# A change to a kernel

A Trainium2 kernel in raw Bass. Each change is traced through the code before it is run; then its result is given, and at the end why.

## The inputs

From the reference program:

~~~python
D_MODEL = 1024
BATCH = 1
SEQ = 512
DEPTH = 1
ROPE_THETA = 10000.0
NORM_EPS = 1e-6
GN_EPS = 1e-5
RET_HEADS = 4
RET_DK = 64
RET_DV = 128
RET_CHUNK = 128
NSA_HEADS = 8
NSA_KV_HEADS = 2
NSA_DK = 64
NSA_GROUP = NSA_HEADS // NSA_KV_HEADS
CMP_BLOCK = 32
CMP_STRIDE = 16
CMP_HID = 256
SLC_BLOCK = 64
SLC_TOPK = 16
SLC_LOCAL = 2
WINDOW = 512
NSA_QBLOCK = 128
SEL_BIG = 1e9
NEG = -1e30
D_RET = RET_HEADS * RET_DV
D_NSA = NSA_HEADS * NSA_DK
D_MIX = D_RET + D_NSA
RET_QK = RET_HEADS * RET_DK
NSA_KV = NSA_KV_HEADS * NSA_DK
NSA_GATES = 3 * NSA_HEADS
SPLITS = [RET_QK, RET_QK, D_RET, D_RET, D_NSA] + [NSA_KV] * 6 + [NSA_GATES]
IN_COLS = sum(SPLITS)
D_FF = 2816
CONV_WIDTH = 3
DEPTH_2 = 2
N_EVEN = (DEPTH_2 + 1) // 2
N_ODD = DEPTH_2 // 2
A_WIDTH = D_MODEL // 2
A_HEADS = 4
A_HEAD_DIM = A_WIDTH // A_HEADS
MLSTM_CHUNK = 128
CONV_WIDTH_2 = 5
B_WIDTH = D_MODEL - A_WIDTH
B_GROUPS = 4
B_GROUP_DIM = B_WIDTH // B_GROUPS
SGU_CHUNK = 128
C_HEADS = 16
C_NOPE = 64
C_V = 64
def setup_inputs(seed=0):
    out = dict(first_inputs(seed))
    for name, value in second_inputs(seed + 1).items():
        if name != "x":
            out[name + "_2"] = value
    return out
def setup_inputs(seed=0):
    import zlib
    import numpy as np
    out = dict(_drawn_inputs(seed))
    spreads = {}
    factors = {'ret_gn_w': 3.466,
     'cmp_k_pos': 25.682,
     'cmp_v_pos': 4.902,
     'norm_mix_post': 2.976,
     'norm_ffn_pre': 3.06,
     'norm_ffn_post': 4.345,
     'ab_norm_2': 5.133,
     'ab_head_g_2': 64.0,
     'ab_v_g_2': 8.0,
     'ab_bs_2': 8.0,
     'c_norm_2': 8.0,
     'c_q_g_2': 8.0,
     'c_kv_g_2': 22.784,
     'ffn_norm_2': 11.411,
     'final_norm_2': 22.54}
    for name, (base, spread) in spreads.items():
        noise = np.random.default_rng([zlib.crc32(name.encode()), seed]).standard_normal(out[name].shape)
        drawn = base * np.exp(spread * noise) if base else spread * noise
        out[name] = __import__('jax').numpy.asarray(drawn.astype(out[name].dtype))
    for name, factor in factors.items():
        out[name] = (out[name] * factor).astype(out[name].dtype)
    return out
~~~

## The kernel

This version passes the check below. Parts that the changes do not touch are left out, as marked.

~~~python
from contextlib import ExitStack
import numpy as np
import concourse.bass as bass
from concourse import mybir
F32 = mybir.dt.float32
F32R = mybir.dt.float32r
BF16 = mybir.dt.bfloat16
I32 = mybir.dt.int32
ACT = mybir.ActivationFunctionType
ALU = mybir.AluOpType
AX = mybir.AxisListType
P = 128
S = 512
NT = S // P
D = 1024
KD = D // P
PANEL = 1024
NEG = -1e30
HALF_SWAP = [*range(16, 32), *range(16)]
RET_Q, RET_K, RET_V, RET_G = 0, 2, 4, 8
CMP_IN, NSA_Q, NSA_K, NSA_V, NSA_GATE = 12, 14, 18, 20, 24
CMP_W1, CMP_W2, OUT1 = 25, 33, 34
FF0 = 42
FF0_CHUNKS = [8, 8, 6]
AB_GATE = FF0 + sum(2 * c + KD for c in FF0_CHUNKS)
AB_QK = AB_GATE + 1
AB_V, AB_O, AB_VB, AB_U = AB_QK + 8, AB_QK + 12, AB_QK + 16, AB_QK + 20
OUT2 = AB_U + 4
FF1 = OUT2 + KD
FF_CHUNKS = 4
C_IN = FF1 + FF_CHUNKS * 16
MLA_V = C_IN + 6
MLA = MLA_V + 2
HEADS = 16
OUT3 = MLA + HEADS
FF2 = OUT3 + KD
PANELS_USED = FF2 + FF_CHUNKS * 16
PANELS = (PANELS_USED + 2 + 3) // 4 * 4
def columns(*parts):
    at, out = 0, {}
    for name, n in parts:
        out[name] = (at, n)
        at += n
    return out, at
SMALL, SMALL_N = columns(
# ... lines 46 to 49 left out
FIRST, FIRST_N = columns(("rope_c", 512), ("rope_s", 512), ("cmp_c", 32), ("cmp_s", 32), ("decay", 2048))
SECOND, SECOND_N = columns(("sgu_b", 512), ("g_v", 512), ("ws_t", 512))
MASKS, MASKS_N = columns(("ident", 128), ("q_k", 128), ("k_q", 128), ("cmp_q_k", 128), ("cmp_k_q", 512))
def plus(v, i, k):
    return v if i is None else i * k + v
NORM_LIST = (
# ... lines 56 to 60 left out
NORM = {}
for _n, (_name, _k, _d, _e) in enumerate(NORM_LIST):
    NORM[_name] = (_n, sum(q[1] for q in NORM_LIST[:_n]), _k, _d, _e)
SPLIT_NORMS = ("mix_pre", "ffn_pre", "ab", "ffn1", "c", "ckv", "cq", "ffn2")
SPLITS_BEFORE = {}
_at = 0
for _name in SPLIT_NORMS:
    SPLITS_BEFORE[_name] = _at
    _at += NORM[_name][2]
def output_of(panel):
    return panel if panel <= CMP_W1 else panel - 2 if panel <= MLA_V else panel - 2 - 2 - HEADS
def attention_memory(sb, c, tag="a"):
    return dict(
        pr=sb("pr" + tag, [P, 4, S], F32, c), shift=sb("shift" + tag, [4, 2, S], F32R, c),
        negm=sb("negm" + tag, [P, 2, 4], F32, c), mx=sb("mx" + tag, [P, 2, 4], F32, c), w4=sb("w4" + tag, [P, 4], F32, c),
        by_token=sb("by_token" + tag, [P, 2, NT, P], F32, c), term=sb("term" + tag, [P, NT, 64], F32, c))
def build(nc, A):
    with ExitStack() as ctx:
        build_in(nc, A, ctx)
def build_in(nc, A, ctx):
    def sb(name, shape, dt, c=ctx):
        return c.enter_context(nc.sbuf_tensor(name, shape, dt))
    def sem(name):
        return ctx.enter_context(nc.semaphore(name))
    x = sb("x", [P, KD, S], F32)
# ... lines 86 to 96 left out
    ps = ctx.enter_context(nc.psum_tensor("ps", [P, 8, S], F32))
    with ExitStack() as c:
        first = sb("first", [P, FIRST_N], F32, c)
        rq_hi, rq_lo = sb("rq_hi", [P, 2, S], F32R, c), sb("rq_lo", [P, 2, S], F32R, c)
        rk_hi, rk_lo = sb("rk_hi", [P, 2, S], F32R, c), sb("rk_lo", [P, 2, S], F32R, c)
# ... lines 102 to 158 left out
    ones = small[:, SMALL["ones"][0]:SMALL["ones"][0] + P]
    ident = small[:, SMALL["ident"][0]:SMALL["ident"][0] + P]
    def col(name, n=0, k=1):
        return small[:, SMALL[name][0] + n:SMALL[name][0] + n + k]
    def mask(name):
        return masks[:, MASKS[name][0]:MASKS[name][0] + MASKS[name][1]]
    def table(t, where, name):
        return t[:, where[name][0]:where[name][0] + where[name][1]]
    raw_in = [sem(f"raw_in{n}") for n in range(4)]
    consts_in, x_in, first_in, second_in, pos_in = (sem(n) for n in (
        "consts_in", "x_in", "first_in", "second_in", "pos_in"))
    w_hi_ready, w_lo_ready, panel_read, tile_out, ev_used = (sem(n) for n in (
        "w_hi_ready", "w_lo_ready", "panel_read", "tile_out", "ev_used"))
    sq_ready, acc_ready, ss_ready, ms_ready, inv_ready, inv_diag, inv_wide, normed, n_hi, n_lo = (sem(n) for n in (
        "sq_ready", "acc_ready", "ss_ready", "ms_ready", "inv_ready", "inv_diag", "inv_wide", "normed", "n_hi", "n_lo"))
    dve_step, pool_set, x_ready, mix_ready = (sem(n) for n in ("dve_step", "pool_set", "x_ready", "mix_ready"))
    cmp_in_ready, cmp_hid_ready, cmp_ready, v_ready = (sem(n) for n in (
        "cmp_in_ready", "cmp_hid_ready", "cmp_ready", "v_ready"))
    turned, turned_high = sem("turned"), sem("turned_high")
    v_copied, q_proj, q_scaled, q_high, q_low, k_proj, k_high, k_low = (sem(n) for n in (
        "v_copied", "q_proj", "q_scaled", "q_high", "q_low", "k_proj", "k_high", "k_low"))
    ret_s, ret_p, ret_pv, ret_o = (sem(n) for n in ("ret_s", "ret_p", "ret_pv", "ret_o"))
    mx_ready, mx_done, negm_ready, negm_turned, shift_ready, s_ready, exp_done, pv_done = (sem(n) for n in (
        "mx_ready", "mx_done", "negm_ready", "negm_turned", "shift_ready", "s_ready", "exp_done", "pv_done"))
    o_used = sem("o_used")
    conv_done, gelu_done, hid_ready, hid_hi_ready, hid_lo_ready = (sem(n) for n in (
        "conv_done", "gelu_done", "hid_ready", "hid_hi_ready", "hid_lo_ready"))
    gate_raw, gate_abs, gate_exp, gate_ln, scan_sum, scan_floor, floor_exp, a_ready, a_turned, a_col = (sem(n) for n in (
        "gate_raw", "gate_abs", "gate_exp", "gate_ln", "scan_sum", "scan_floor", "floor_exp", "a_ready", "a_turned",
        "a_col"))
    vb_ms, vb_inv, sgu_ready, sgu_read, qk_conv, qk_silu = (sem(n) for n in (
        "vb_ms", "vb_inv", "sgu_ready", "sgu_read", "qk_conv", "qk_silu"))
    row_wide, row_out, ml_s, ml_diag, ml_decay, ml_p, ml_pv, ml_read, ml_o = (sem(n) for n in (
        "row_wide", "row_out", "ml_s", "ml_diag", "ml_decay", "ml_p", "ml_pv", "ml_read", "ml_o"))
    ang_ready, trig_ready = sem("ang_ready"), sem("trig_ready")
    stored = sem("stored")
    units = []
    for t in range(4):
        for half in range(2):
            for s in range(3):
# ... lines 199 to 202 left out
                units.append(dict(q=(nq_hi[r, t, :], nq_lo[r, t, :]), k=k, v=v, half=half, scale=0.125, at=at1, s=s, t=t,
                                  kind="cmp" if s == 0 else "causal", tiles=1 if s == 0 else NT, gate=s * 8 + half * 4 + t,
                                  pair=t, last=half == 1 and s == 2))
    NSA_UNITS = len(units)
    for u in range(HEADS):
# ... lines 208 to 213 left out
    MIX_BEFORE = [4 + p if p < 4 else 16 + p - 4 for p in range(12)]
# ... lines 215 to 226 left out
    X_WRITES = {}
    def down_tile(pe, dense, panel, i, tiles, hidden, c):
        dense(panel, i, moving=(hid_hi, hid_lo), tiles=tiles,
              **({} if hidden is None else dict(ready=hid_lo_ready, base=plus(hidden, c, 8))))
    def down(pe, dense, panel, tiles, hidden):
        for k in range(KD):
            down_tile(pe, dense, panel + k, None, tiles, hidden if k == 0 else None, None)
    block = ctx.enter_context(nc.Block())
    @block.sync
    def _(sp):
        for n in range(4):
            sp.dma_start(raw[:, n, :], A["panels"][n]).then_inc(raw_in[n], 16)
        with sp.Fori(1, PANELS // 4) as i:
            for n in range(4):
                sp.wait_ge(w_lo_ready, i * 4 + (n - 3))
                sp.dma_start(raw[:, n, :], A["panels"][i * 4 + n]).then_inc(raw_in[n], 16)
        first_norm = NORM["final"][1]
        for k in range(KD):
            sp.wait_ge(normed, first_norm + k + 1)
            sp.dma_start(A["out"][k], y[:, k, :]).then_inc(stored, 16)
        sp.wait_ge(stored, 16 * KD)
# ... lines 248 to 257 left out
        def inverse_root(name):
            n = NORM[name][0]
            pool.wait_ge(ms_ready, n + 1)
            nc.gpsimd.tensor_tensor(r4[:, 1, :], r4[:, 0, :], col("minus_half", 0, 4), ALU.pow).then_inc(inv_ready, 1)
# ... lines 262 to 274 left out
    def _(pe):
        def product(out, a, b, start, stop):
            nc.tensor.matmul(out, a[0], b[0], start=start, stop=False)
            nc.tensor.matmul(out, a[0], b[1], start=False, stop=False)
            return nc.tensor.matmul(out, a[1], b[0], start=False, stop=stop)
        def w(panel, a, b):
            return w_hi[:, panel % 2, a:b], w_lo[:, panel % 2, a:b]
        def dense(panel, i=None, moving=(h_hi, h_lo), tiles=KD, ready=None, base=0, most=None):
            o = output_of(panel)
            pe.wait_ge(w_lo_ready, plus(panel + 1, i, 4))
            if o >= 4:
                pe.wait_ge(tile_out, plus(o - 3, i, 4))
            for k in range(tiles):
                if ready is not None:
                    pe.wait_ge(ready, base + k + 1 if most is None else min(base + k + 1, most))
                last = product(ps[:, o % 4, :], w(panel, k * P, (k + 1) * P), (moving[0][:, k, :], moving[1][:, k, :]),
                               k == 0, k == tiles - 1)
            last.then_inc(panel_read, 1)
        def token_major(panel, width):
            o = output_of(panel)
            pe.wait_ge(tile_out, o)
            for c in range(4):
                pe.wait_ge(w_lo_ready, panel + c + 1)
                for kk in range(2):
                    for t in range(NT):
                        kt = 2 * c + kk
                        at = slice(t * P, (t + 1) * P)
                        last = product(ps[:, (o + t) % 4, 0:width], (h_hi[:, kt, at], h_lo[:, kt, at]),
                                       w(panel + c, kk * 512, kk * 512 + width), kt == 0, kt == KD - 1)
                last.then_inc(panel_read, 1)
        def norm(name):
            n, before, tiles, width, _ = NORM[name]
            pe.wait_ge(acc_ready, before + tiles)
            for t in range(NT):
                last = nc.tensor.matmul(ps[:, 6, t:t + 1], tmp[:, 2, t * P:(t + 1) * P], ones[:, 0:1], start=True, stop=True)
            last.then_inc(ss_ready, 1)
            pe.wait_ge(inv_diag, n + 1)
            if before:
                pe.wait_ge(normed, before)
            nc.tensor.matmul(ps[:, 7, :], ones, tmp[:, 3, :], start=True, stop=True).then_inc(inv_wide, 1)
        def maxima(u, tiles=range(NT)):
            n, (q, _), (k, _) = u["n"], u["q"], u["k"]
            if u["kind"] == "cmp":
                if n:
                    pe.wait_ge(mx_done, 4 * n)
                for t in range(NT):
                    out = ps[:, 2, t * 32:(t + 1) * 32]
                    nc.tensor.matmul(out, mask("ident"), mask("cmp_q_k")[:, t * 32:(t + 1) * 32], start=True, stop=False)
                    last = nc.tensor.matmul(out, q[:, t * P:(t + 1) * P], k[:, 0:32], start=False, stop=True)
                last.then_inc(mx_ready, 4)
                return
            for t in tiles:
                keys = (t + 1) * P if u["kind"] == "causal" else S
                out = ps[:, 2 + t % 2, :]
                if 4 * n + t >= 2:
                    pe.wait_ge(mx_done, 4 * n + t - 1)
                last = nc.tensor.matmul(out[:, 0:keys], q[:, t * P:(t + 1) * P], k[:, 0:keys], start=True,
                                        stop=u["kind"] != "causal")
                if u["kind"] == "causal":
                    last = nc.tensor.matmul(out[:, keys - P:keys], mask("ident"), mask("q_k"), start=False, stop=True)
                last.then_inc(mx_ready, 1)
        def turn(u):
            n = u["n"]
            pe.wait_ge(negm_ready, n + 1)
            if n:
                pe.wait_ge(shift_ready, n)
            if n >= 2:
                pe.wait_ge(o_used, n - 1)
            nc.tensor.matmul(ps[0:4, 6 + n % 2, 384:512], u["at"]["negm"][:, n % 2, :], ident, start=True,
                             stop=True).then_inc(negm_turned, 1)
        def scores(u, kt):
            n, m = u["n"], u["first"] + kt
            a = kt * P if u["kind"] == "causal" else 0
            out = ps[:, 4 + m % 2, :]
            pe.wait_ge(shift_ready, n + 1)
            if m >= 2:
                pe.wait_ge(exp_done, m - 1)
            nc.tensor.matmul(out[:, a:S], ones_r[:, :], u["at"]["shift"][:, n % 2, a:S], start=True, stop=False)
            if u["kind"] == "causal":
                nc.tensor.matmul(out[:, a:a + P], mask("ident"), mask("k_q"), start=False, stop=False)
            if u["kind"] == "cmp":
                nc.tensor.matmul(out[:, :], mask("ident"), mask("cmp_k_q"), start=False, stop=False)
            k = (u["k"][0][:, kt * P:(kt + 1) * P], u["k"][1][:, kt * P:(kt + 1) * P])
            product(out[:, a:S], k, (u["q"][0][:, a:S], u["q"][1][:, a:S]), False, True).then_inc(s_ready, 1)
        def values(u, kt):
            n, m = u["n"], u["first"] + kt
            pe.wait_ge(exp_done, m + 1)
            if kt == 0 and n >= 2:
                pe.wait_ge(o_used, n - 1)
            for t in range(kt if u["kind"] == "causal" else 0, NT):
                last = nc.tensor.matmul(ps[:, 6 + n % 2, t * 65:(t + 1) * 65], u["at"]["pr"][:, m % 4, t * P:(t + 1) * P],
                                        u["v"](kt), start=kt == 0 and t == 0, stop=kt == u["tiles"] - 1,
                                        skip_group_check=True)
            last.then_inc(pv_done, 1)
        def turn_pair(u):
            pe.wait_ge(o_used, u["n"] + 1)
            if u["k_mix"] % 8:
                pe.wait_ge(mix_ready, MIX_BEFORE[u["pair"]])
            for t in range(NT):
                last = nc.tensor.transpose(ps[:, 1, t * P:(t + 1) * P], u["at"]["by_token"][:, u["pair"] % 2, t, :], ident)
            last.then_inc(turned, 1)
        pe.wait_ge(consts_in, 32)
        pe.wait_ge(x_in, 16)
# ... lines 378 to 386 left out
        pe.wait_ge(tile_out, o - 3)
        for t in range(NT):
            for k in range(KD):
                at = slice(t * P, (t + 1) * P)
# ... lines 391 to 419 left out
        for h in range(4):
            r = slice(64 * (h % 2), 64 * (h % 2) + 64)
            def ret_values(m, kt):
                pe.wait_ge(ret_p, m + 1)
                nc.tensor.matmul(ps[:, h % 2, kt * P:S], rv[:, kt, h * P:(h + 1) * P], at1["pr"][:, m % 4, kt * P:S],
                                 start=kt == 0, stop=kt == NT - 1).then_inc(ret_pv, 1)
            if h >= 2:
                pe.wait_ge(ret_o, h - 1)
            for kt in range(NT):
                m = 4 * h + kt
                if m >= 2:
                    pe.wait_ge(ret_p, m - 1)
                at = slice(kt * P, (kt + 1) * P)
                product(ps[:, 4 + m % 2, kt * P:S], (rk_hi[r, h // 2, at], rk_lo[r, h // 2, at]),
                        (rq_hi[r, h // 2, kt * P:S], rq_lo[r, h // 2, kt * P:S]), True, True).then_inc(ret_s, 1)
                if kt:
                    ret_values(m - 1, kt - 1)
# ... lines 437 to 441 left out
        pe.wait_ge(cmp_ready, 3)
        nsa = units[:NSA_UNITS]
        pe.wait_ge(mix_ready, 4)
        maxima(nsa[0])
        maxima(nsa[1])
        turn(nsa[0])
        for n, u in enumerate(nsa):
            ahead = nsa[n + 2] if n + 2 < NSA_UNITS else None
            apart = ahead is not None and ahead["kind"] != "cmp"
            scores(u, 0)
            if u["tiles"] > 1:
                scores(u, 1)
            if ahead is not None:
                maxima(ahead, range(0, 1))
            values(u, 0)
            if apart:
                maxima(ahead, range(1, 2))
            if n + 1 < NSA_UNITS:
                turn(nsa[n + 1])
            if n and nsa[n - 1]["last"]:
                turn_pair(nsa[n - 1])
            if u["tiles"] > 1:
                scores(u, 2)
                values(u, 1)
            if apart:
                maxima(ahead, range(2, 3))
            if u["tiles"] > 1:
                scores(u, 3)
                values(u, 2)
            if apart:
                maxima(ahead, range(3, 4))
            if u["tiles"] > 1:
                values(u, 3)
        turn_pair(nsa[-1])
        def dense_run(panel, count, **first):
            for j in range(4):
                dense(panel + j, **(first if j == 0 else {}))
            if count > 4:
                with pe.Fori(1, count // 4) as i:
                    for j in range(4):
                        dense(panel + j, i)
        dense_run(OUT1, KD, ready=mix_ready, base=0)
        norm("mix_post")
        norm("ffn_pre")
        panel, hidden = FF0, 0
        for c, tiles in enumerate(FF0_CHUNKS):
# ... lines 488 to 495 left out
        for panel in range(AB_QK, AB_V):
            dense(panel)
        for t in range(NT):
            if t == 0:
                pe.wait_ge(a_ready, 1)
            last = nc.tensor.matmul(ps[:, 6, t * 64:(t + 1) * 64], la[:, t * P:(t + 1) * P], ident[0:64, 0:64],
                                    start=True, stop=True)
        last.then_inc(a_turned, 1)
# ... lines 504 to 518 left out
        def row(n, h, d, src):
            if n:
                pe.wait_ge(row_out, n)
            nc.tensor.matmul(ps[:, 7, :], ident[0:64, 32 * d + h:32 * d + h + 1].to_broadcast([64, P]), src[:, :],
                             start=True, stop=True).then_inc(row_wide, 1)
        for h in range(4):
            if h:
# ... lines 526 to 531 left out
            def ml_values(m, kt, d, order):
                pe.wait_ge(ml_p, 8 * h + m + 1)
                a, b = (kt * P, S) if d == 0 else (0, (kt + 1) * P)
                begins, ends = kt == (0 if d == 0 else 3), kt == 2
                wt = weights[:, m % 4, a:b]
                nc.tensor.matmul(ps[:, 2 * d, a:b], av[:, kt, h * P:(h + 1) * P], wt, start=begins, stop=ends)
                nc.tensor.matmul(ps[:, 2 * d + 1, a:b], ones, wt, start=begins, stop=ends).then_inc(ml_pv, 1)
            def ml_scores(n, kt):
                if 4 * h + n >= 2:
                    pe.wait_ge(ml_p, 8 * h + 2 * n - 2)
                at = slice(kt * P, (kt + 1) * P)
                product(ps[:, 4 + n % 2, :], (aq_hi[:, 4 + h, at], aq_lo[:, 4 + h, at]), (aq_hi[:, h, :], aq_lo[:, h, :]),
                        True, True).then_inc(ml_s, 1)
            ml_scores(0, 0)
            ml_scores(1, 3)
# ... lines 547 to 559 left out
        def feed_forward(panel, base, hidden, name):
            norm(name)
            dense_run(panel, 8, ready=n_lo, base=SPLITS_BEFORE[name])
            down(pe, dense, panel + 8, 8, hidden)
            with pe.Fori(0, FF_CHUNKS - 1) as c:
                with pe.Fori(0, 2) as j:
                    for n in range(4):
                        dense(panel + 16 + n, c * 4 + j)
                for k in range(4):
                    down_tile(pe, dense, panel + 24 + k, c * 4, 8, hidden + 8 if k == 0 else None, c)
                for k in range(4):
                    down_tile(pe, dense, panel + 28 + k, c * 4, 8, None, None)
# ... lines 572 to 592 left out
        def project_q(n):
            pe.wait_ge(w_lo_ready, MLA + n + 1)
            if n:
                pe.wait_ge(k_low, n)
            for k in range(3):
                last = product(ps[:, 0, :], w(MLA + n, k * P, (k + 1) * P), (cq_hi[:, k, :], cq_lo[:, k, :]), k == 0, k == 2)
            last.then_inc(q_proj, 1)
        def project_k(n):
            pe.wait_ge(q_scaled, n + 1)
            for k in range(2):
                a = 384 + k * P
                last = product(ps[0:64, 0, :], w(MLA + n, a, a + 64), (cq_hi[:, 3 + k, :], cq_lo[:, 3 + k, :]), k == 0, k == 1)
            last.then_inc(panel_read, 1)
        mla = units[NSA_UNITS:]
        project_q(0)
        project_k(0)
        project_q(1)
        project_k(1)
        pe.wait_ge(k_low, 1)
        maxima(mla[0])
        turn(mla[0])
        for n, u in enumerate(mla):
            more = n + 1 < HEADS
            scores(u, 0)
            scores(u, 1)
            if more:
                pe.wait_ge(k_low, n + 2)
                maxima(mla[n + 1], range(0, 2))
            values(u, 0)
            scores(u, 2)
            if more:
                maxima(mla[n + 1], range(2, 4))
            values(u, 1)
            scores(u, 3)
            if n + 2 < HEADS:
                project_q(n + 2)
            values(u, 2)
            if more:
                turn(mla[n + 1])
            if n and mla[n - 1]["last"]:
                turn_pair(mla[n - 1])
            if n + 2 < HEADS:
                project_k(n + 2)
            values(u, 3)
        turn_pair(mla[-1])
        dense_run(OUT3, KD, ready=mix_ready, base=16)
        feed_forward(FF2, 0, sum(FF0_CHUNKS) + 8 * FF_CHUNKS, "ffn2")
        norm("final")
    @block.scalar
    def _(act):
        def split(panel, i=None):
            act.wait_ge(raw_in[panel % 4], plus(16 * (panel // 4 + 1), i, 16))
            if panel >= 2:
                act.wait_ge(panel_read, plus(panel - 1, i, 4))
            nc.scalar.activation(w_hi[:, panel % 2, :], raw[:, panel % 4, :], ACT.Copy).then_inc(w_hi_ready, 1)
        def out(o, func, read, i=None, cols=S, bias=0.0, n=1):
            act.wait_ge(panel_read, plus(read, i, 4))
            if o >= 4:
                act.wait_ge(ev_used, plus(o - 3, i, 4))
            nc.scalar.activation(ev[:, o % 4, 0:cols], ps[:, o % 4, 0:cols], func, bias=bias).then_inc(tile_out, n)
        def step(panel, func=ACT.Copy, i=None, **more):
            act.wait_ge(panel_read, plus(panel + 1, i, 4))
            split(panel + 2, i)
            out(output_of(panel), func, panel + 1, i, **more)
        def token_major(panel, func, cols):
            for c in range(4):
                split(panel + c + 2)
            for t in range(NT):
                out(output_of(panel) + t, func, panel + 4, cols=cols)
        def step_run(panel, count, func=ACT.Copy):
            with act.Fori(0, count // 4) as i:
                for j in range(4):
                    step(panel + j, func, i)
        def squares(name, ready, value):
            _, before, tiles, _, _ = NORM[name]
            act.wait_ge(ready, value)
            for k in range(tiles):
                m = before + k
                if m >= 2:
                    act.wait_ge(acc_ready, m - 1)
                nc.scalar.activation(tmp[:, m % 2, :], norm_source[name][:, k, :], ACT.Square).then_inc(sq_ready, 1)
        def highs(name):
            _, before, tiles, _, _ = NORM[name]
            for k in range(tiles):
                act.wait_ge(normed, before + k + 1)
                nc.scalar.activation(norm_split[name][0][:, k, :], tmp[:, (before + k) % 2, :], ACT.Copy).then_inc(n_hi, 1)
        act.dma_start(small[:], A["small"]).then_inc(consts_in, 16)
        act.dma_start(masks[:], A["masks"]).then_inc(consts_in, 16)
        act.dma_start(x[:], A["x"].rearrange("k p s -> p k s")).then_inc(x_in, 16)
        act.dma_start(first[:], A["first"]).then_inc(first_in, 16)
        split(0)
        split(1)
# ... lines 685 to 691 left out
        for panel in range(CMP_IN, NSA_V):
            step(panel)
        token_major(NSA_V, ACT.Copy, 256)
        step(NSA_GATE, ACT.Sigmoid, cols=P)
        for kv in range(2):
# ... lines 697 to 701 left out
        split(CMP_W2 + 2)
        out(CMP_W1 + 4, ACT.Copy, CMP_W2 + 1, cols=62)
        out(CMP_W1 + 5, ACT.Copy, CMP_W2 + 1, cols=64)
        out(CMP_W1 + 6, ACT.Copy, CMP_W2 + 1, cols=64)
        for h in range(4):
            act.wait_ge(ret_pv, 4 * (h + 1))
            if h >= 2:
                act.wait_ge(normed, NORM[f"ret{h - 2}"][1] + 1)
            nc.scalar.activation(ret_out[:, h % 2, :], ps[:, h % 2, :], ACT.Copy).then_inc(ret_o, 1)
            squares(f"ret{h}", ret_o, h + 1)
        def weights_of(u, kt):
            m = u["first"] + kt
            a = kt * P if u["kind"] == "causal" else 0
            act.wait_ge(s_ready, m + 1)
            if m >= 4:
                act.wait_ge(pv_done, m - 3)
            nc.scalar.activation(u["at"]["pr"][:, m % 4, a:S], ps[:, 4 + m % 2, a:S], ACT.Exp,
                                 scale=u["scale"]).then_inc(exp_done, 1)
        def pair_high(u):
            act.wait_ge(turned, u["pair"] + 1)
            nc.scalar.activation(h_hi[:, u["k_mix"], :], ps[:, 1, :], ACT.Copy).then_inc(turned_high, 1)
        act.wait_ge(normed, NORM["ret3"][1] + 1)
        nsa = units[:NSA_UNITS]
        for n, u in enumerate(nsa):
            for kt in range(u["tiles"]):
                weights_of(u, kt)
                if kt == 0 and n and nsa[n - 1]["last"]:
                    pair_high(nsa[n - 1])
        pair_high(nsa[-1])
        step_run(OUT1, KD)
        squares("mix_post", ev_used, FF0_O)
        squares("ffn_pre", x_ready, KD)
        highs("ffn_pre")
        def hidden_high(k, slot, ready, value):
            act.wait_ge(ready, value)
            nc.scalar.activation(hid_hi[:, k, :], hid_f[:, slot, :], ACT.Copy).then_inc(hid_hi_ready, 1)
        panel, hidden = FF0, 0
        for tiles in FF0_CHUNKS:
            def pair(j, i=None, skip=False):
                a = panel + 2 * j
                step(a, i=i)
                step(a + 1, i=i)
                act.wait_ge(ev_used, plus(output_of(a) + 1, i, 4))
                if hidden + j or i is not None:
                    act.wait_ge(hid_ready, plus(hidden + j, i, 2))
                nc.scalar.activation(act_t[:], conv_t[:, 0, :], ACT.Gelu_apprx_tanh).then_inc(gelu_done, 1)
                if not skip:
                    hidden_high(plus(j - 1, i, 2), (j - 1) % 2, hid_ready, plus(hidden + j, i, 2))
            pair(0, skip=True)
            pair(1)
            with act.Fori(1, tiles // 2) as i:
# ... lines 753 to 783 left out
        for h in range(4):
            if h:
                act.wait_ge(ml_read, 2 * h)
            for n in range(4):
                act.wait_ge(row_wide, 4 * h + n + 1)
                nc.scalar.activation(rows[:, n, :], ps[:, 7, :], ACT.Copy).then_inc(row_out, 1)
            for n, kt in enumerate((0, 3, 1, 2)):
                for d in range(2):
# ... lines 792 to 803 left out
        def feed_forward(panel, name):
            squares(name, ev_used, output_of(panel))
            highs(name)
            def chunk(c):
                o = output_of(panel)
                def tile(k, i, skip=False):
                    step(panel + k, ACT.Relu, i)
                    if not skip:
                        hidden_high(k - 1, (k - 1) % 2, ev_used, plus(o + k, i, 4))
                i = None if c is None else c * 4
                for k in range(8):
                    tile(k, i, k == 0)
                hidden_high(7, 1, ev_used, plus(o + 8, i, 4))
                for k in range(8):
                    step(panel + 8 + k, ACT.Copy, i)
            with act.Fori(0, FF_CHUNKS) as c:
                chunk(c)
# ... lines 821 to 834 left out
        for j in range(8):
            t, half = j % 4, j // 4
            act.wait_ge(*((v_ready, j + 1) if j < 7 else (panel_read, MLA)))
            nc.scalar.activation(mla_v[:, t, 8 * half:8 * half + 8, 0:64], ps[:, j % 4, :].rearrange("p (h d) -> p h d", h=8),
                                 ACT.Copy).then_inc(v_copied, 1)
        def q_of(n):
            act.wait_ge(q_scaled, n + 1)
            nc.scalar.activation(qf_hi[:, n % 2, :], q_f[:, :], ACT.Copy).then_inc(q_high, 1)
        def k_of(n):
            act.wait_ge(panel_read, MLA + n + 1)
            nc.scalar.activation(kf_hi[0:64, n % 2, :], ps[0:64, 0, :], ACT.Copy).then_inc(k_high, 1)
            split(MLA + n + 2)
        mla = units[NSA_UNITS:]
        split(MLA)
        split(MLA + 1)
        for n in range(2):
            q_of(n)
            k_of(n)
        for n, u in enumerate(mla):
            for kt in range(4):
                weights_of(u, kt)
            if n + 2 < HEADS:
                q_of(n + 2)
            if n and mla[n - 1]["last"]:
                pair_high(mla[n - 1])
            if n + 2 < HEADS:
                k_of(n + 2)
        pair_high(mla[-1])
        step_run(OUT3, KD)
        feed_forward(FF2, "ffn2")
        squares("final", ev_used, output_of(PANELS_USED))
    @block.vector
    def _(dve):
        V = nc.vector
        so_far, loop = {}, {"i": None, "each": {}}
        def signal(ins, s, n=1, wait=True):
            so_far[s] = so_far.get(s, 0) + n
            ins.then_inc(s, n)
            if wait:
                dve.wait_ge(s, plus(so_far[s], loop["i"], loop["each"].get(s, 0)))
        def link(ins):
            signal(ins, dve_step)
        def enter(i, each, first=0):
            for s, k in each.items():
                so_far[s] = so_far.get(s, 0) - k * first
            loop["i"], loop["each"], loop["start"], loop["first"] = i, each, dict(so_far), first
        def leave(turns):
            for s, k in loop["each"].items():
                assert so_far.get(s, 0) - loop["start"].get(s, 0) == k, s
                so_far[s] += k * (turns - 1 + loop["first"])
            loop["i"], loop["each"] = None, {}
        def low(panel, i=None):
            dve.wait_ge(w_hi_ready, plus(panel + 1, i, 4))
            signal(V.tensor_tensor(w_lo[:, panel % 2, :], raw[:, panel % 4, :], w_hi[:, panel % 2, :].bitcast(F32),
                            ALU.subtract), w_lo_ready, wait=False)
        def take(panel, i=None, extra=0):
            low(panel + 2, i)
            o = output_of(panel)
            dve.wait_ge(tile_out, plus(o + 1, i, 4))
            return ev[:, o % 4, :]
        def take_four(panel):
            for c in range(4):
                low(panel + c + 2)
            for t in range(NT):
                dve.wait_ge(tile_out, output_of(panel) + t + 1)
                yield t, ev[:, (output_of(panel) + t) % 4, :]
        def used(ins):
            signal(ins, ev_used)
        def parts(hi, lo, src):
            link(V.tensor_copy(hi, src))
            return V.tensor_tensor(lo, src, hi.bitcast(F32), ALU.subtract)
        def wide(t4, n=P):
            return t4.unsqueeze(2).to_broadcast([t4.shape[0], 4, n])
        def fours(t):
            return t.rearrange("p (a b) -> p a b", a=4)
        def rope(src, dst, c, s, swapped):
            link(V.stream_shuffle(swapped, src, HALF_SWAP))
            link(V.tensor_tensor(swapped, swapped, s, ALU.mult))
            link(V.tensor_tensor(dst, src, c, ALU.mult))
            link(V.tensor_tensor(dst, dst, swapped, ALU.add))
# ... lines 915 to 930 left out
        def scaled(name, k, gain, out=None):
            m = NORM[name][1] + k
            out = tmp[:, m % 2, :] if out is None else out
            signal(V.scalar_tensor_tensor(out, norm_source[name][:, k, :], gain, ps[:, 7, :], ALU.mult, ALU.mult), normed)
# ... lines 935 to 939 left out
            def lower(k):
                dve.wait_ge(n_hi, at + k + 1)
                signal(V.tensor_tensor(lo[:, k, :], tmp[:, (before + k) % 2, :], hi[:, k, :].bitcast(F32), ALU.subtract), n_lo)
# ... lines 943 to 949 left out
        def norm_add(name):
            inverse(name)
            _, before, tiles, _, _ = NORM[name]
            for k in range(tiles):
                scaled(name, k, col(norm_gain[name], k))
                dve.wait_ge(normed, before + k + 1)
                signal(V.tensor_tensor(x[:, k, :], x[:, k, :], tmp[:, (before + k) % 2, :], ALU.add), x_ready)
        def norm_head(name, gain, gate, k):
            inverse(name)
            before = NORM[name][1]
            t = tmp[:, before % 2, :]
            scaled(name, 0, gain)
            dve.wait_ge(normed, before + 1)
            link(V.tensor_tensor(t, t, gate, ALU.mult))
            signal(parts(h_hi[:, k, :], h_lo[:, k, :], t), mix_ready)
        def take_run(panel, n, each):
            with dve.Fori(0, n // 4) as i:
                enter(i, {ev_used: 4, w_lo_ready: 4})
                for j in range(4):
                    each(j, i, take(panel + j, i))
                leave(n // 4)
# ... lines 971 to 977 left out
        def rope_parts(src, hi, lo):
            rope(src, tmp[:, 2, :], c64, s64, tmp[:, 3, :])
            used(parts(hi, lo, tmp[:, 2, :]))
# ... lines 981 to 1054 left out
                signal(V.tensor_tensor(at1["pr"][:, m % 4, kt * P:S], ps[:, 4 + m % 2, kt * P:S],
                                decay[:, 512 * h:512 * h + S - kt * P], ALU.mult), ret_p)
            if h:
                norm_head(f"ret{h - 1}", col("gn", h - 1), rg[:, h - 1, :], h - 1)
        norm_head("ret3", col("gn", 3), rg[:, 3, :], 3)
        def largest(u, tiles=range(NT)):
            n, at = u["n"], u["at"]
            if u["kind"] == "cmp":
                if tiles.start == 0:
                    dve.wait_ge(mx_ready, 4 * n + 4)
                    signal(V.tensor_reduce(at["mx"][:, n % 2, :], ps[:, 2, 0:P].rearrange("p (a b) -> p a b", a=4), AX.X,
                                           ALU.max), mx_done, 4, wait=False)
            else:
                for t in tiles:
                    keys = (t + 1) * P if u["kind"] == "causal" else S
                    dve.wait_ge(mx_ready, 4 * n + t + 1)
                    signal(V.tensor_reduce(at["mx"][:, n % 2, t:t + 1], ps[:, 2 + t % 2, 0:keys], AX.X, ALU.max), mx_done,
                           wait=False)
            if tiles.stop < NT:
                return
            dve.wait_ge(mx_done, 4 * n + 4)
            signal(V.tensor_scalar(at["negm"][:, n % 2, :], at["mx"][:, n % 2, :], -1e20, -1.0, ALU.max, ALU.mult), negm_ready,
                   wait=False)
        def shift_of(u):
            n = u["n"]
            dve.wait_ge(negm_turned, n + 1)
            signal(V.tensor_tensor(fours(u["at"]["shift"][:, n % 2, :]),
                                   ps[0:4, 6 + n % 2, 384:512].unsqueeze(1).to_broadcast([4, 4, P]),
                                   ident[0:4, 0:4].unsqueeze(2).to_broadcast([4, 4, P]), ALU.mult), shift_ready, wait=False)
        def result(u):
            n, at = u["n"], u["at"]
            dve.wait_ge(pv_done, u["first"] + u["tiles"])
            if u["pair"] % 4 >= 2 and u["half"] == 0 and u["s"] == 0:
                dve.wait_ge(turned, u["pair"] - 1)
            by = ps[:, 6 + n % 2, 0:NT * 65].rearrange("p (t d) -> p t d", t=NT)
            w4 = at["w4"][:].unsqueeze(2)
            if u["gate"] is None:
                link(V.reciprocal(w4, by[:, :, 64:65]))
            else:
                link(V.tensor_scalar(w4, by[:, :, 64:65], 1e-30, None, ALU.max))
                link(V.reciprocal(at["w4"][:], at["w4"][:]))
                link(V.tensor_tensor(at["w4"][:], at["w4"][:], gates[:, :, u["gate"]], ALU.mult))
            total = at["by_token"][:, u["pair"] % 2, :, 64 * u["half"]:64 * u["half"] + 64]
            if u["s"] == 0:
                signal(V.tensor_tensor(total, by[:, :, 0:64], wide(at["w4"][:], 64), ALU.mult), o_used)
            else:
                link(V.tensor_tensor(at["term"][:], by[:, :, 0:64], wide(at["w4"][:], 64), ALU.mult))
                signal(V.tensor_tensor(total, total, at["term"][:], ALU.add), o_used)
        def pair_low(u):
            dve.wait_ge(turned_high, u["pair"] + 1)
            k = u["k_mix"]
            signal(V.tensor_tensor(h_lo[:, k, :], ps[:, 1, :], h_hi[:, k, :].bitcast(F32), ALU.subtract), mix_ready, wait=False)
        nsa = units[:NSA_UNITS]
        largest(nsa[0])
        largest(nsa[1])
        shift_of(nsa[0])
        for n, u in enumerate(nsa):
            if n:
                result(nsa[n - 1])
            if n + 2 < NSA_UNITS:
                largest(nsa[n + 2], range(0, 2))
# ... lines 1116 to 1129 left out
        def hidden_low(k, slot, value):
            dve.wait_ge(hid_hi_ready, value)
            signal(V.tensor_tensor(hid_lo[:, k, :], hid_f[:, slot, :], hid_hi[:, k, :].bitcast(F32), ALU.subtract), hid_lo_ready)
        panel, hidden = FF0, 0
        for c, tiles in enumerate(FF0_CHUNKS):
# ... lines 1135 to 1139 left out
                    def tap(n):
                        at = plus(conv0 + (2 * q + side) * 3 + n, i, 12)
                        return small[:, at:at + 1] if i is None else small[:, bass.ds(at, 1)]
# ... lines 1143 to 1159 left out
            def gather(j, i, src):
                k = plus(j, i, 4)
                if c == 0:
                    used(V.tensor_copy(y[:, k, :], src))
                else:
                    used(V.tensor_tensor(y[:, k, :], y[:, k, :], src, ALU.add))
# ... lines 1166 to 1182 left out
        def scan_all(op):
            for n in range(9):
                a, b = n % 2, 1 - n % 2
                V.tensor_tensor(scan[0:32, b, mid], scan[0:32, a, mid], scan[0:32, a, 256 - 2 ** n:768 - 2 ** n], op)
                link(V.tensor_tensor(scan[32:64, b, mid], scan[32:64, a, mid], scan[32:64, a, 256 + 2 ** n:768 + 2 ** n], op))
# ... lines 1188 to 1201 left out
            def tap(k):
                return small[:, conv1 + 5 * n + k:conv1 + 5 * n + k + 1]
            def add_tap(k, a, b):
                return V.scalar_tensor_tensor(t[:, a:b], src[:, a + k - 2:b + k - 2], tap(k), t[:, a:b], ALU.mult, ALU.add)
# ... lines 1206 to 1228 left out
        def gt_u(g):
            return gt[:, g, :] if g < 3 else qk_f[:, 0, :]
# ... lines 1231 to 1268 left out
        def feed_forward(panel, name, hidden):
            norm_split_of(name)
            o = output_of(panel)
            with dve.Fori(0, FF_CHUNKS) as c:
                enter(c, {ev_used: 16, w_lo_ready: 16, hid_lo_ready: 8})
                i = c * 4
                for k in range(8):
                    src = take(panel + k, i)
                    used(V.tensor_tensor(hid_f[:, k % 2, :], src, src, ALU.mult))
                    if k:
                        hidden_low(k - 1, (k - 1) % 2, plus(hidden + k, c, 8))
                hidden_low(7, 1, plus(hidden + 8, c, 8))
                for k in range(8):
                    src = take(panel + 8 + k, i)
                    used(V.tensor_tensor(x[:, k, :], x[:, k, :], src, ALU.add))
                leave(FF_CHUNKS)
        def add_to_x(j, i, src):
            used(V.tensor_tensor(x[:, plus(j, i, 4), :], x[:, plus(j, i, 4), :], src, ALU.add))
# ... lines 1287 to 1293 left out
        TWO_PI, MAGIC = 2 * np.pi, 1.5 * 2.0 ** 23
# ... lines 1295 to 1326 left out
        def q_scale(n):
            dve.wait_ge(q_proj, n + 1)
            if n:
                dve.wait_ge(q_low, n)
            signal(V.tensor_tensor(q_f[:, :], ps[:, 0, :], q_turn[:, :], ALU.mult), q_scaled, wait=False)
        def q_lower(n):
            dve.wait_ge(q_high, n + 1)
            signal(V.tensor_tensor(qf_lo[:, n % 2, :], q_f[:, :], qf_hi[:, n % 2, :].bitcast(F32), ALU.subtract), q_low,
                   wait=False)
        def k_lower(n):
            dve.wait_ge(k_high, n + 1)
            dve.wait_ge(q_low, n + 1)
            signal(V.tensor_tensor(kf_lo[0:64, n % 2, :], ps[0:64, 0, :], kf_hi[0:64, n % 2, :].bitcast(F32), ALU.subtract),
                   k_low, wait=False)
            low(MLA + n + 2)
        mla = units[NSA_UNITS:]
# ... lines 1343 to 1375 left out
def swapped_order():
    return np.concatenate([np.arange(0, 16), np.arange(32, 48), np.arange(16, 32), np.arange(48, 64)])
def by_feature(w, cols):
    cols = np.asarray(cols)
    out = np.zeros((len(cols) // P, P, PANEL), np.float32)
    for n in range(len(cols) // P):
        c = cols[n * P:(n + 1) * P]
        block = np.zeros((w.shape[0], P), np.float32)
        block[:, c >= 0] = w[:, c[c >= 0]]
        kt = w.shape[0] // P
        out[n, :, :kt * P] = block.reshape(kt, P, P).transpose(1, 0, 2).reshape(P, kt * P)
    return out
def by_token(w, width):
    out = np.zeros((4, P, 2, 512), np.float32)
    out[:, :, :, :width] = w.reshape(4, 2, P, width).transpose(0, 2, 1, 3)
    return out.reshape(4, P, PANEL)
# ... lines 1392 to 1416 left out
    def down(w, at, tiles):
        part = w[at * P:(at + tiles) * P]
        return by_feature(part, np.arange(D))
    up, dn = a["ffn_w_up"][0], a["ffn_w_down"][0]
    half, at = up.shape[1] // 2, 0
    for tiles in FF0_CHUNKS:
# ... lines 1423 to 1432 left out
    def feed_forward(n):
        for c in range(FF_CHUNKS):
            out.append(by_feature(a["ffn_w1_2"][n], np.arange(c * 1024, (c + 1) * 1024)))
            out.append(down(a["ffn_w2_2"][n], c * 8, 8))
# ... lines 1437 to 1441 left out
    mla = np.zeros((HEADS, P, PANEL), np.float32)
# ... lines 1443 to 1455 left out
def lay_small(a):
    out = np.zeros((P, SMALL_N), np.float32)
    def put(name, value):
        at, n = SMALL[name]
        out[:, at:at + n] = value
    def columns_of(v):
        return np.asarray(v).reshape(-1, P).T
# ... lines 1463 to 1476 left out
    at = SMALL["gate_b"][0]
# ... lines 1478 to 1480 left out
    put("freq", np.tile(freq, 8)[:, None])
    put("rope_sign", np.tile(np.repeat([-1.0, 1.0], 16), 4)[:, None])
    put("minus_half", -0.5)
    return out
def rope_tables(positions):
    inv = 1.0 / (np.float32(10000.0) ** (np.arange(0, 64, 2, dtype=np.float32) / np.float32(64)))
    ang = (positions.astype(np.float32)[:, None] * inv.astype(np.float32)[None, :]).astype(np.float64)
    p = np.arange(P)
    f = p % 16 + 16 * (p // 32 % 2)
    sign = np.where(p % 32 < 16, -1.0, 1.0)
    return np.cos(ang)[:, f].T, np.sin(ang)[:, f].T * sign[:, None]
def lay_first():
    out = np.zeros((P, FIRST_N), np.float32)
    def put(name, value):
        at = FIRST[name][0]
        out[:, at:at + value.shape[1]] = value
# ... lines 1497 to 1507 left out
def lay_second(a):
    out = np.zeros((P, SECOND_N), np.float32)
    out[:, 0:512] = a["ab_bs_2"][0].reshape(1, 512)
    out[:, 512:1024] = a["ab_v_g_2"][0][None, :]
    out[:, 1024:] = a["ab_ws_2"][0].transpose(2, 0, 1).reshape(P, 512)
    return out
def lay_masks(dtype):
    out = np.zeros((P, MASKS_N), np.float32)
    def put(name, value):
        out[:, MASKS[name][0]:MASKS[name][0] + value.shape[1]] = value
# ... lines 1518 to 1527 left out
def kernel(**inputs):
# ... lines 1529 to 1538 left out
    dram = {name[3:]: nc.dram_tensor(name, v.shape, mybir.dt.from_np(v.dtype), kind="ExternalInput").ap()
            for name, v in arrays.items()}
    dram["out"] = nc.dram_tensor("out_0", (KD, P, S), F32, kind="ExternalOutput").ap()
# ... lines 1542 to 1545 left out
~~~

## The check

Each version is built for the chip and then run in the instruction-level simulator with its race detector on. The run must end, and the outputs must be finite and agree with the reference within bounds. A version can fail by a data race, a semaphore race, a deadlock, NaN or inf, wrong values, a read of memory that it has not written, or a refusal by the build. The simulator fills memory that was never written with NaN and refuses most reads of bytes that still belong to an earlier tile. The race detector takes semaphore waits and drains, with what follows from them, as order. Queue order serves between TensorE's matmuls and transposes, except in the row-tile case below; on another engine it does not order a compute instruction's write after an earlier compute instruction's read, whatever the distance. It also counts as data races, when nothing orders them, two engines on one PSUM bank and 32-partition quadrant, reads included; two matmuls from different row tiles of one tiling mode into one bank and quadrant; and two Pool instructions in which different Q7 cores both read or both write the same 16 partitions, the cores being counted from each operand's start partition. A wait on an engine's compute instruction covers its earlier compute instructions. Most reads of SBUF or PSUM bytes last written under another tensor's name are refused, padding included.

## Change 1, to the kernel above

~~~diff
--- before.py
+++ after.py
@@ -73,7 +73,7 @@
     return dict(
         pr=sb("pr" + tag, [P, 4, S], F32, c), shift=sb("shift" + tag, [4, 2, S], F32R, c),
         negm=sb("negm" + tag, [P, 2, 4], F32, c), mx=sb("mx" + tag, [P, 2, 4], F32, c), w4=sb("w4" + tag, [P, 4], F32, c),
-        by_token=sb("by_token" + tag, [P, 2, NT, P], F32, c), term=sb("term" + tag, [P, NT, 64], F32, c))
+        osb=sb("osb" + tag, [65, 2, S], F32, c), by_token=sb("by_token" + tag, [P, 2, NT, P], F32, c), term=sb("term" + tag, [P, NT, 64], F32, c))
 def build(nc, A):
     with ExitStack() as ctx:
         build_in(nc, A, ctx)
@@ -180,7 +180,7 @@
     ret_s, ret_p, ret_pv, ret_o = (sem(n) for n in ("ret_s", "ret_p", "ret_pv", "ret_o"))
     mx_ready, mx_done, negm_ready, negm_turned, shift_ready, s_ready, exp_done, pv_done = (sem(n) for n in (
         "mx_ready", "mx_done", "negm_ready", "negm_turned", "shift_ready", "s_ready", "exp_done", "pv_done"))
-    o_used = sem("o_used")
+    o_used, o_out, o_turned = sem("o_used"), sem("o_out"), sem("o_turned")
     conv_done, gelu_done, hid_ready, hid_hi_ready, hid_lo_ready = (sem(n) for n in (
         "conv_done", "gelu_done", "hid_ready", "hid_hi_ready", "hid_lo_ready"))
     gate_raw, gate_abs, gate_exp, gate_ln, scan_sum, scan_floor, floor_exp, a_ready, a_turned, a_col = (sem(n) for n in (
@@ -340,7 +340,7 @@
                 pe.wait_ge(shift_ready, n)
             if n >= 2:
                 pe.wait_ge(o_used, n - 1)
-            nc.tensor.matmul(ps[0:4, 6 + n % 2, 384:512], u["at"]["negm"][:, n % 2, :], ident, start=True,
+            nc.tensor.matmul(ps[0:4, 7, 384:512], u["at"]["negm"][:, n % 2, :], ident, start=True,
                              stop=True).then_inc(negm_turned, 1)
         def scores(u, kt):
             n, m = u["n"], u["first"] + kt
@@ -358,14 +358,21 @@
             product(out[:, a:S], k, (u["q"][0][:, a:S], u["q"][1][:, a:S]), False, True).then_inc(s_ready, 1)
         def values(u, kt):
             n, m = u["n"], u["first"] + kt
+            a = kt * P if u["kind"] == "causal" else 0
             pe.wait_ge(exp_done, m + 1)
-            if kt == 0 and n >= 2:
-                pe.wait_ge(o_used, n - 1)
-            for t in range(kt if u["kind"] == "causal" else 0, NT):
-                last = nc.tensor.matmul(ps[:, 6 + n % 2, t * 65:(t + 1) * 65], u["at"]["pr"][:, m % 4, t * P:(t + 1) * P],
-                                        u["v"](kt), start=kt == 0 and t == 0, stop=kt == u["tiles"] - 1,
-                                        skip_group_check=True)
-            last.then_inc(pv_done, 1)
+            if kt == 0 and n:
+                pe.wait_ge(o_out, n)
+            nc.tensor.matmul(ps[0:65, 6, a:S], u["v"](kt), u["at"]["pr"][:, m % 4, a:S], start=kt == 0,
+                             stop=kt == u["tiles"] - 1).then_inc(pv_done, 1)
+        def turn_result(u):
+            n = u["n"]
+            pe.wait_ge(o_out, n + 1)
+            if n:
+                pe.wait_ge(o_used, n)
+            for t in range(NT):
+                last = nc.tensor.transpose(ps[:, 7, t * 65:(t + 1) * 65], u["at"]["osb"][:, n % 2, t * P:(t + 1) * P],
+                                           ident[0:65, 0:65])
+            last.then_inc(o_turned, 1)
         def turn_pair(u):
             pe.wait_ge(o_used, u["n"] + 1)
             if u["k_mix"] % 8:
@@ -451,6 +458,8 @@
             scores(u, 0)
             if u["tiles"] > 1:
                 scores(u, 1)
+            if n:
+                turn_result(nsa[n - 1])
             if ahead is not None:
                 maxima(ahead, range(0, 1))
             values(u, 0)
@@ -472,6 +481,7 @@
                 maxima(ahead, range(3, 4))
             if u["tiles"] > 1:
                 values(u, 3)
+        turn_result(nsa[-1])
         turn_pair(nsa[-1])
         def dense_run(panel, count, **first):
             for j in range(4):
@@ -615,6 +625,8 @@
             more = n + 1 < HEADS
             scores(u, 0)
             scores(u, 1)
+            if n:
+                turn_result(mla[n - 1])
             if more:
                 pe.wait_ge(k_low, n + 2)
                 maxima(mla[n + 1], range(0, 2))
@@ -634,6 +646,7 @@
             if n + 2 < HEADS:
                 project_k(n + 2)
             values(u, 3)
+        turn_result(mla[-1])
         turn_pair(mla[-1])
         dense_run(OUT3, KD, ready=mix_ready, base=16)
         feed_forward(FF2, 0, sum(FF0_CHUNKS) + 8 * FF_CHUNKS, "ffn2")
@@ -717,6 +730,12 @@
                 act.wait_ge(pv_done, m - 3)
             nc.scalar.activation(u["at"]["pr"][:, m % 4, a:S], ps[:, 4 + m % 2, a:S], ACT.Exp,
                                  scale=u["scale"]).then_inc(exp_done, 1)
+        def result_of(u):
+            n = u["n"]
+            act.wait_ge(pv_done, u["first"] + u["tiles"])
+            if n >= 2:
+                act.wait_ge(o_turned, n - 1)
+            nc.scalar.activation(u["at"]["osb"][:, n % 2, :], ps[0:65, 6, :], ACT.Copy).then_inc(o_out, 1)
         def pair_high(u):
             act.wait_ge(turned, u["pair"] + 1)
             nc.scalar.activation(h_hi[:, u["k_mix"], :], ps[:, 1, :], ACT.Copy).then_inc(turned_high, 1)
@@ -725,8 +744,11 @@
         for n, u in enumerate(nsa):
             for kt in range(u["tiles"]):
                 weights_of(u, kt)
+                if kt == 0 and n:
+                    result_of(nsa[n - 1])
                 if kt == 0 and n and nsa[n - 1]["last"]:
                     pair_high(nsa[n - 1])
+        result_of(nsa[-1])
         pair_high(nsa[-1])
         step_run(OUT1, KD)
         squares("mix_post", ev_used, FF0_O)
@@ -853,12 +875,15 @@
         for n, u in enumerate(mla):
             for kt in range(4):
                 weights_of(u, kt)
+                if kt == 0 and n:
+                    result_of(mla[n - 1])
             if n + 2 < HEADS:
                 q_of(n + 2)
             if n and mla[n - 1]["last"]:
                 pair_high(mla[n - 1])
             if n + 2 < HEADS:
                 k_of(n + 2)
+        result_of(mla[-1])
         pair_high(mla[-1])
         step_run(OUT3, KD)
         feed_forward(FF2, "ffn2")
@@ -1079,14 +1104,14 @@
             n = u["n"]
             dve.wait_ge(negm_turned, n + 1)
             signal(V.tensor_tensor(fours(u["at"]["shift"][:, n % 2, :]),
-                                   ps[0:4, 6 + n % 2, 384:512].unsqueeze(1).to_broadcast([4, 4, P]),
+                                   ps[0:4, 7, 384:512].unsqueeze(1).to_broadcast([4, 4, P]),
                                    ident[0:4, 0:4].unsqueeze(2).to_broadcast([4, 4, P]), ALU.mult), shift_ready, wait=False)
         def result(u):
             n, at = u["n"], u["at"]
-            dve.wait_ge(pv_done, u["first"] + u["tiles"])
+            dve.wait_ge(o_turned, n + 1)
             if u["pair"] % 4 >= 2 and u["half"] == 0 and u["s"] == 0:
                 dve.wait_ge(turned, u["pair"] - 1)
-            by = ps[:, 6 + n % 2, 0:NT * 65].rearrange("p (t d) -> p t d", t=NT)
+            by = ps[:, 7, 0:NT * 65].rearrange("p (t d) -> p t d", t=NT)
             w4 = at["w4"][:].unsqueeze(2)
             if u["gate"] is None:
                 link(V.reciprocal(w4, by[:, :, 64:65]))
~~~

### Trace

1. Hunks in order.
- `attention_memory` gains `osb`, [65, 2, 512] F32: 2·512·4 = 4096 bytes per partition, placed before `by_token` and `term`.
- New semaphores `o_out` and `o_turned`.
- `turn` and `shift_of` use bank 7, columns 384:512, instead of bank `6 + n % 2`.
- `values` now puts V stationary and `pr` moving, writes `ps[0:65, 6, a:S]`, and waits on `o_out`. Its `o_used` wait is gone.
- New `turn_result`: four transposes from `osb` into bank 7, columns 0:260. It is called after the early scores of the next unit and after both loops.
- New `result_of` on ScalarE: bank 6 to `osb`, called after `weights_of(u, 0)` of the next unit and after both loops.
- `result` waits `o_turned` instead of `pv_done` and reads bank 7.

2. Arithmetic of `values`. Formerly each t gave pr.T @ v, [128, 65]. Now v.T @ pr gives [65, 512-a]. For a causal unit, kt=0 writes columns 0:512 with `start=True`; kt=1 adds 128:512, kt=2 adds 256:512, kt=3 adds 384:512 with stop. Query block t so receives kt=0..t, as before. The start clears the bits of bank 6 in the quadrants written (partitions 0-95), and no other group is open in that bank; `turn`, itself `start=True` and `stop=True`, has moved away. The Trainium skill's PSUM page says a matmul without `first_mm` adds where the bit is set; kt=0 set all 512 columns. The cmp unit has one tile, a=0, start and stop both true. All 65×512 read values are therefore written.

3. Could the removal of `skip_group_check=True` upset a group check, since stop covers only 384:512? `ret_values` has the same shape of group: `ps[:, h % 2, kt * P:S]`, `start=kt == 0, stop=kt == NT - 1`, without that flag, followed by a full-width ScalarE read. The new group is now a nested one of that kind, and only one is open, so the flag has no overlapping groups left to cover.

4. Operand legality. V is [128, 65], at most 128 stationary columns; moving width is at most 512; output is at most 512 fp32, one bank. The dtype pair is the old one with roles exchanged. The transpose takes in [65, 128] and `ident[0:65, 0:65]`, giving [128, 65] fp32. Four of them end at column 260 within bank 7. Each transpose may clear the bits, but none accumulates and data stays. ScalarE reads PSUM and writes SBUF on 65 partitions from 0, which is legal. Row tiles: contractions of 128 and 65 both need the full-height tile from row 0, so no two row tiles meet in bank 7.

5. Bank 6: can PE write while ScalarE reads? `result_of(n-1)` waits `pv_done >= first + tiles` of unit n-1, i.e. its last value matmul. The next write is `values(n, 0)`, which has `pe.wait_ge(o_out, n)`, met only when `result_of(n-1)` completed. First trip n=0 has no wait; the earlier users of bank 6 are the ret norms, and `mix_ready >= 4` on the DVE's last norm work precedes. At n=24, `o_out >= 24` was reached by `result_of(nsa[-1])`; bank 6 was also this unit's bank before.

6. Bank 7, three kinds of access.
- `turn(0)`: last reader was `scaled("ret3")` on VectorE; `mix_ready >= 4` is a later VectorE increment, so it covers it.
- `turn(1)`, in trip 0: `shift_ready >= 1`, so `shift_of(0)` has read.
- Trip 1: `scores(1, 0)` waits `shift_ready >= 2`, then `turn_result(0)` writes. `shift_of(1)` has already read.
- `turn(2)`: `o_used >= 1`, so `result(0)` has finished reading bank 7.
- Middle trip 10: `scores(10,0)` needs `shift_ready >= 11`; `turn_result(9)` needs `o_out >= 10` and `o_used >= 9`; `turn(11)` needs `o_used >= 10`, i.e. `result(9)`.
- Last trip 23: `turn_result(22)`, no turn; then `turn_result(23)` waits `o_used >= 23`, so `result(22)` is over.
Thus no PE write to bank 7 overlaps a VectorE read.

7. MLA, n from 24. `turn(mla[0])` now hits bank 7, which the preceding norms' `scaled` read. `pe.wait_ge(k_low, 1)` stands before `maxima(mla[0])`; `k_low` is a VectorE increment after those norms. `turn_result(24)` comes after `scores(25, 0)` with `shift_ready >= 26`. `turn(26)` waits `o_used >= 25`, which is `result(24)`. The tail `turn_result(39)` waits `o_used >= 39`.

8. `osb` reuse. `result_of(n)` writes slot n%2 and waits `o_turned >= n-1`, i.e. unit n-2 has been transposed. For n=2 the value is 1: unit 0. For n=24 it is 23, already met. PE reads `osb` only after `o_out >= n+1`. ScalarE fills the whole [65, 512] slot under this name first.

9. Deadlock in NSA? Trip n: PE issues scores(n,0), scores(n,1), then waits for `o_out >= n`. ScalarE needs `s_ready` of scores(n,0), an old `pv_done`, then `pv_done` of unit n-1, all issued before. scores(n,1) needs only the previous unit's exponentials. `result(n-1)` on VectorE opens its trip n and needs `o_turned >= n`, issued before `maxima(ahead)`, `turn(n+1)` and `turn_pair(n-1)`. The one danger is `shift_of(n)` standing behind `result(n-1)`, since `scores(n,0)` precedes `turn_result(n-1)`. `shift_of(0)` is before the loop, and in-loop lines are left out. However, the old `turn(n+1)` already required `o_used >= n`, and sits in PE's trip n; its natural counterpart `shift_of(n+1)` follows `result(n-1)` in VectorE's trip n, leaving `shift_of(n)` in trip n-1. `pair_high(n-1)` comes after `result_of(n-1)`, so ScalarE does not block the chain.

10. Deadlock in MLA? PE's `turn_result(n-1)` waits on ScalarE after `k_of(n+1)` of trip n-1, whose `project_k(n+1)` was issued before `values(n-1,3)`. `q_of` likewise. The VectorE loop is left out; only an order with `result(n-1)` ahead of `shift_of(n)` would hang, and `turn(n)` is issued before `values(n-1,3)`, so shift-first is the expected order. This stays a residual risk.

11. Semaphores: `o_out` is raised by ScalarE alone, `o_turned` by PE alone, each monotonic and in order. Removed waits: `o_used` in `values` protected banks that `result` read; `turn_result` and `turn` now carry it. `pv_done` in `result` is implied through `o_out` and `o_turned`. The `pr` slot guard `pv_done >= m-3` is intact, with one increment per kt.

12. Space: growth is 4 KiB per attention memory; the allocations are largely left out, so the total cannot be formed. `by_token` and `term` shift, but first writes in MLA come after waits through PE and VectorE.

13. Weighing: no printed line yields a fault. The riskiest new access is `turn_result` into bank 7 beside VectorE's reads; `pe.wait_ge(o_used, n)` together with the preceding `shift_ready` wait in `scores` closes it. Residual risks are the unseen MLA order on VectorE and SBUF space. The forecast is that the version should pass.

Verdict before the run: it passes the check (chance of passing: 80 in 100).

### Result

The version passed the check.

## Why change 1 passed

A near version deadlocked:

~~~text
DeadlockException: Deadlock detected!
simulate(): machine quiescent with 51 timeline(s) still parked — deadlock:
  core 0 I-11831: parked on SemWait { wait: SyncWait { sync_type: semaphore, id: 149, ant_name: Some("negm_turned"), wait_mode: sem_ge_imm, wait_value: Some(2), wait_reg: None }, receive_overhead_ns: 7 }
  core 0 I-1305: parked on SemWait { wait: SyncWait { sync_type: semaphore, id: 154, ant_name: Some("o_used"), wait_mode: sem_ge_imm, wait_value: Some(1), wait_reg: None }, receive_overhead_ns: 29 }
[cut]
~~~

From that version to this one:

~~~diff
--- before.py
+++ after.py
@@ -339,6 +339,6 @@
             if n:
                 pe.wait_ge(shift_ready, n)
-            if n:
-                pe.wait_ge(o_used, n)
+            if n >= 2:
+                pe.wait_ge(o_used, n - 1)
             nc.tensor.matmul(ps[0:4, 7, 384:512], u["at"]["negm"][:, n % 2, :], ident, start=True,
                              stop=True).then_inc(negm_turned, 1)
~~~

The easiest place to break is the moment at which PE, in trip n, issues `turn(nsa[n + 1])` into bank 7. `result(n-1)` must have finished reading that bank, yet PE must not wait for a result whose transposes it has not issued. `pe.wait_ge(o_used, n - 1)`, met with n+1, asks for `o_used >= n`, that is `result(n-1)`. Its `turn_result(nsa[n - 1])` was issued earlier in the same trip. `turn(1)` has no `o_used` wait and needs none: nothing has been transposed yet, and `shift_ready >= 1` shows that `shift_of(0)` has read.

The near version waited one result further: `pe.wait_ge(o_used, n)` under `if n:`. In trip 0 `turn(1)` then asks for `o_used >= 1`. `result(0)` needs `o_turned >= 1`, and `turn_result(0)` stands in PE's trip 1, behind that wait. The message fits: one timeline is parked on `o_used` 1 (likely PE in `turn(1)`) and one on `negm_turned` 2 (likely VectorE in `shift_of(1)`). The rule comes from the code: each engine's stream is in order, so a wait cannot depend on an instruction queued behind it.

In the other direction, `turn_result` waits `o_used >= n` before overwriting, and the preceding `scores` waits for `shift_ready`.

On a chip. No chip run of this version is shown, and a pass in the simulator leaves that open.

The trace in hindsight. The forecast was right. Steps 6 and 9 decided it: step 6 counts `turn(2)` at `o_used >= 1` and `turn(11)` at `o_used >= 10`, and step 9 places `turn_result(n-1)` ahead of `turn(n+1)` in PE's trip.

Step 10 is false in "only an order with `result(n-1)` ahead of `shift_of(n)` would hang". With MLA numbering, `result(n-1)` ahead of `q_scale(n+1)` would hang too: `project_k(n+1)` waits for `q_scaled` in PE's trip n-1, before `turn_result(n-1)`.

Steps 9 and 10 guessed the left-out VectorE order; steps 5 and 7 leaned on left-out norm order, step 12 on unseen allocations. The pass settles these doubts for the simulator: no hang, the build accepts the space, and the group without `skip_group_check` is accepted.

To carry over. When a result gains an extra pass through PE that is issued one trip later, recount every PE wait on that result's semaphore, from the first trip on: it may ask only for results whose PE part is already issued, yet together with PE's other waits (here those on `shift_ready`) must cover the last reader of the shared bank.
